# A change to a kernel

A Trainium2 kernel in raw Bass. Each change is traced through the code before it is run; then its result is given, and at the end why.

## The inputs

From the reference program:

~~~python
D_MODEL = 1024
BATCH = 1
SEQ = 256
DEPTH = 1
DEC_BATCH = 1
DEC_SEQ = 1024
PAST_LEN = 256
GRID_W = 64
D_MIX = D_MODEL
D_ATTN = D_MIX // 2
D_HYENA = D_MIX - D_ATTN
HEAD_DIM = 64
N_HEADS = D_ATTN // HEAD_DIM
WIN_ROWS = 8
WIN_COLS = 16
Q_COLS = 16
K_COLS = Q_COLS + WIN_COLS
Q_BLOCK = 128
HYENA_ORDER = 2
SHORT_CONV = 3
FILTER_EMB = 33
FILTER_BANDS = (FILTER_EMB - 1) // 2
FILTER_HIDDEN = 64
DECAY_TARGET = 1e-2
SHORT_DECAY_PCT = 0.3
LONG_DECAY_PCT = 1.5
MOD_SHIFT = 0.05
N_EXPERTS = 16
EC_FACTOR = 2
EXPERT_FF = 2816
N_MOD = 6
EPS = 1e-6
NEG_INF = -1e30
kernel_name = 'hybrid_natten_hyena_ec_diffusion_step'
_drawn_inputs = setup_inputs
def setup_inputs(seed: int = 0) -> dict:
    key = jax.random.key(seed)
    ks = jax.random.split(key, 32)
    d = D_MODEL
    c3 = 3 * D_HYENA
    def nrm(k, shape, scale):
        return scale * jax.random.normal(k, shape, jnp.float32)
    return {
        'x_prompt': nrm(ks[0], (BATCH, SEQ, d), 1.0),
        'x_sample': nrm(ks[1], (DEC_BATCH, DEC_SEQ, d), 1.0),
        'cache_k': nrm(ks[2], (DEC_BATCH, DEPTH, N_HEADS, PAST_LEN, HEAD_DIM), 1.0),
        'cache_v': nrm(ks[3], (DEC_BATCH, DEPTH, N_HEADS, PAST_LEN, HEAD_DIM), 1.0),
        'c': nrm(ks[4], (DEC_BATCH, d), 1.0),
        'c_ctx': nrm(ks[5], (d,), 1.0),
        'norm1_g': 1.0 + nrm(ks[6], (DEPTH, d), 0.01),
        'norm2_g': 1.0 + nrm(ks[7], (DEPTH, d), 0.01),
        'w_ada': nrm(ks[8], (DEPTH, d, N_MOD * d), 0.5 * d ** -0.5),
        'b_ada': nrm(ks[9], (DEPTH, N_MOD * d), 0.02),
        'w_in': nrm(ks[10], (DEPTH, d, 3 * D_ATTN + c3), d ** -0.5),
        'w_out': nrm(ks[11], (DEPTH, D_MIX, d), D_MIX ** -0.5),
        'out_g_attn': 1.0 + nrm(ks[12], (DEPTH, D_ATTN), 0.01),
        'out_g_hyena': 1.0 + nrm(ks[13], (DEPTH, D_HYENA), 0.01),
        'rpb': nrm(ks[14], (DEPTH, N_HEADS, 2 * WIN_ROWS - 1, 2 * WIN_COLS - 1), 0.5),
        'conv_w': nrm(ks[15], (DEPTH, SHORT_CONV, c3), SHORT_CONV ** -0.5),
        'conv_b': nrm(ks[16], (DEPTH, c3), 0.02),
        'filt_w1': nrm(ks[17], (DEPTH, FILTER_EMB, FILTER_HIDDEN), FILTER_EMB ** -0.5),
        'filt_b1': nrm(ks[18], (DEPTH, FILTER_HIDDEN), 0.5),
        'filt_w2': nrm(ks[19], (DEPTH, FILTER_HIDDEN, FILTER_HIDDEN), FILTER_HIDDEN ** -0.5),
        'filt_b2': nrm(ks[20], (DEPTH, FILTER_HIDDEN), 0.5),
        'filt_w3': nrm(ks[21], (DEPTH, FILTER_HIDDEN, 2 * HYENA_ORDER * D_HYENA), FILTER_HIDDEN ** -0.5),
        'filt_freq': 1.0 + nrm(ks[22], (DEPTH, FILTER_HIDDEN), 0.01),
        'hyena_bias': nrm(ks[23], (DEPTH, HYENA_ORDER, D_HYENA), 0.5),
        'w_router': nrm(ks[24], (DEPTH, d, N_EXPERTS), d ** -0.5),
        'w1': nrm(ks[25], (DEPTH, N_EXPERTS, d, EXPERT_FF), d ** -0.5),
        'w3': nrm(ks[26], (DEPTH, N_EXPERTS, d, EXPERT_FF), d ** -0.5),
        'w2': nrm(ks[27], (DEPTH, N_EXPERTS, EXPERT_FF, d), EXPERT_FF ** -0.5),
        'final_g': 1.0 + nrm(ks[28], (d,), 0.01),
    }
def setup_inputs(seed=0):
    import zlib
    import numpy as np
    out = dict(_drawn_inputs(seed))
    spreads = {}
    factors = {'norm1_g': 5.763,
     'norm2_g': 8.0,
     'out_g_attn': 8.0,
     'out_g_hyena': 8.0,
     'conv_b': 5.477,
     'filt_freq': 8.0,
     'final_g': 5.471}
    for name, (base, spread) in spreads.items():
        noise = np.random.default_rng([zlib.crc32(name.encode()), seed]).standard_normal(out[name].shape)
        drawn = base * np.exp(spread * noise) if base else spread * noise
        out[name] = __import__('jax').numpy.asarray(drawn.astype(out[name].dtype))
    for name, factor in factors.items():
        out[name] = (out[name] * factor).astype(out[name].dtype)
    return out
~~~

## The kernel

This version passes the check below. Parts that the changes do not touch are left out, as marked.

~~~python
from contextlib import ExitStack
import numpy as np
import concourse.bass as bass
from concourse import mybir
F32 = mybir.dt.float32
F32R = mybir.dt.float32r
U32 = mybir.dt.uint32
ALU = mybir.AluOpType
ACT = mybir.ActivationFunctionType
AX = mybir.AxisListType
D = 1024
KT = D // 128
TP, TS = 256, 1024
T = TP + TS
NTT = T // 128
DA = DH = 512
NH, HD = 8, 64
GW, WR, WC = 64, 8, 16
QC, KC = 16, 32
KR = 12
NWIN = KR * KC
NCTX = 256
NE, FF = 16, 2816
FT = FF // 128
CAP_S, CAP_P = 2 * TS // NE, 2 * TP // NE
CAP = CAP_S + CAP_P
NQ = 128 // CAP_P
EPS = 1e-6
NEG = -1e30
CH = 1024
NF = 20
class Phase:
    def __init__(self, nc, name):
        self.nc, self.name, self.stack, self.sems = nc, name, ExitStack(), []
    def __enter__(self):
        return self
# ... lines 37 to 43 stand in the diff
        return self.stack.enter_context(self.nc.psum_tensor(f"{self.name}_{name}", shape, dt))
    def sem(self, name):
        self.sems.append(self.nc.alloc_semaphore(f"{self.name}_{name}"))
        return self.sems[-1]
    def block(self):
        return self.stack.enter_context(self.nc.Block())
class Chain:
    def __init__(self, eng, sem, base=0):
        self.eng, self.sem, self.n, self.base = eng, sem, 0, base
    def __call__(self, ins):
        ins.then_inc(self.sem, 1)
        self.n += 1
        self.eng.wait_ge(self.sem, self.base + self.n)
class Stream:
    def __init__(self, ph, nr, ns, used, per=1):
        self.nr, self.ns, self.used, self.per = nr, ns, used, per
        self.raw = ph.sb("raw", [128, nr, CH])
        self.hi = ph.sb("hi", [128, ns, CH], F32R)
        self.lo = ph.sb("lo", [128, ns, CH], F32R)
        self.landed = [ph.sem(f"raw_landed{i}") for i in range(nr)]
        self.hi_done = ph.sem("hi_done")
        self.lo_done = ph.sem("lo_done")
    def start_pe(self, pe):
        pe.sem_inc(self.used, self.ns * self.per)
    def start_dve(self, dve):
        dve.sem_inc(self.lo_done, self.nr)
    def load(self, sp, base, c, src):
        sp.wait_ge(self.lo_done, base + c + 1)
        sp.dma_start(self.raw[:, c % self.nr, :], src).then_inc(self.landed[c % self.nr], 16)
    def split_hi(self, act, laps, base, c):
        act.wait_ge(self.landed[c % self.nr], (laps + c // self.nr) * 16 + 16)
        act.wait_ge(self.used, (base + c + 1) * self.per)
        act.activation(self.hi[:, c % self.ns, :], self.raw[:, c % self.nr, :], ACT.Copy).then_inc(self.hi_done, 1)
    def split_lo(self, dve, base, c):
        dve.wait_ge(self.hi_done, base + c + 1)
        dve.tensor_tensor(self.lo[:, c % self.ns, :], self.raw[:, c % self.nr, :],
                          self.hi[:, c % self.ns, :].bitcast(F32), ALU.subtract).then_inc(self.lo_done, 1)
    def ready(self, pe, base, c):
        pe.wait_ge(self.lo_done, base + c + 1 + self.nr)
    def tile(self, part, c, j, n=128):
        return part[:, c % self.ns, j * n:(j + 1) * n]
VD = NH * (HD + 1)
PRE = 6
QK_ORDER = [0, 4] + list(range(8, NF)) + [1, 5, 2, 6, 3, 7]
class Carry:
    def __init__(self, nc, keep):
        self.tiles = keep.enter_context(nc.sbuf_tensor("carry_tiles", [128, PRE * D], F32))
        self.q0, self.k0 = self.tiles[:, 0:T], self.tiles[:, T:2 * T]
        self.ck0 = self.tiles[:, 2 * T:2 * T + NCTX]
        self.bias0 = self.tiles[:, 2 * T + NCTX:2 * T + NCTX + 8 * NWIN]
        self.s_head, self.s_vw = nc.alloc_semaphore("carry_head_landed"), nc.alloc_semaphore("carry_vw_landed")
        self.u = self.tiles[:, 0:4 * T].rearrange("p (c t) -> p c t", c=4)
        self.basis_p = self.tiles[:, 4 * T:4 * T + CH]
        self.s_u, self.s_bp = nc.alloc_semaphore("carry_u_landed"), nc.alloc_semaphore("carry_basis_landed")
    def mixing(self, nc, keep):
        self.wide = keep.enter_context(nc.sbuf_tensor("carry_wide", [128, 8 * CH], F32R))
        self.flex = keep.enter_context(nc.sbuf_tensor("carry_flex", [128, 11 * DH], F32))
    def at(self, f):
        return self.flex[:, f * T:(f + 1) * T]
    def windows(self, nc, keep):
        self.vw = keep.enter_context(nc.sbuf_tensor("carry_vw", [128, 4, 4, VD], F32))
def head_loads(eng, a, g, h, q, k, ck, sem):
    row = h * HD
    for half in (slice(0, 64), slice(64, 128)):
        eng.dma_start(q[half], g["QKH"][row:row + HD, :]).then_inc(sem, 16)
        eng.dma_start(k[half], g["QKH"][DA + row:DA + row + HD, :]).then_inc(sem, 16)
        eng.dma_start(ck[half], a["cache_kT"][row:row + HD, :]).then_inc(sem, 16)
def projection(nc, a, g, carry):
    NS, NR, NV = 4, 3, 4
    GRP = [(0, 2), (2, 4), (6, 4)]
    BLK = [(0, 512), (512, 512), (1024, 256)]
    with Phase(nc, "proj") as ph:
        s_mm = ph.sem("mm")
        st = Stream(ph, NR, NS, s_mm, 3)
        M0 = 3 * (NS + NV)
        xrest = ph.sb("xr", [128, NTT - PRE, D])
        hh = ph.sb("hh", [128, KT, T], F32R)
        hl = ph.sb("hl", [128, KT, T], F32R)
        vstage = ph.sb("vstage", [128, 2, NH, HD + 1])
        ss = ph.sb("ss", [128, NTT])
        rr = ph.sb("rr", [128, NTT])
        r2 = ph.sb("r2", [128, NTT])
        root = ph.sb("root", [128, NTT])
        bank = [ph.ps(f"bank{i}", [128, 512]) for i in range(8)]
        s_x = [ph.sem(f"x_landed{i}") for i in range(NTT)]
        s_ss, s_sq, s_r, s_xs, s_xn = ph.sem("ss"), ph.sem("sqrt"), ph.sem("recip"), ph.sem("rstd_steps"), ph.sem("x_normed")
        s_tr, s_h, s_hh, s_hl = ph.sem("tr"), ph.sem("h"), ph.sem("hh"), ph.sem("hl")
        s_evd, s_eva = ph.sem("ev_dve"), ph.sem("ev_act")
# ... lines 132 to 430 left out
def attention(nc, a, g, carry):
    NT = NH * NTT
    HV = HD + 1
    with Phase(nc, "attn") as ph:
# ... lines 435 to 736 left out
def filters(nc, a, g, carry):
# ... lines 738 to 752 left out
    with Phase(nc, "filt") as ph:
# ... lines 754 to 1305 left out
def hyena(nc, a, g, carry):
# ... lines 1307 to 1310 left out
    with Phase(nc, "hy") as ph:
# ... lines 1312 to 1648 left out
def mix_and_route(nc, a, g, carry):
# ... lines 1650 to 1653 left out
    with Phase(nc, "mix") as ph:
# ... lines 1655 to 2106 left out
def experts(nc, a, g):
# ... lines 2108 to 2121 left out
    with Phase(nc, "exp") as ph:
# ... lines 2123 to 2571 left out
        v = (np.sin(th) if kind == "sin" else np.cos(th)).reshape(MT, 128, 128)
        tiles += list(v)
    n = -(-len(tiles) // 8)
    tiles += [np.zeros((128, 128))] * (n * 8 - len(tiles))
    kb = np.stack(tiles).reshape(n, 8, 128, 128).transpose(0, 2, 1, 3).reshape(n, 128, CH)
    rowf = np.full((128, 3), 1.0 / L)
    rowf[0, 0] = 0.5 / L
    c = lambda v: np.ascontiguousarray(v, dtype=f32)
    return {f"z_{s}": c(z), f"win_{s}": c(wd), f"wmid_{s}": c(win[2 * M:2 * M + 1]), f"kbasis_{s}": c(kb), f"rowf_{s}": c(rowf)}
def rounded(v):
    return ((v.view(np.uint32) + np.uint32(0x800)) & np.uint32(0xFFFFF000)).view(np.float32)
def convolution_constants(s, L):
    M, MT = L // 2, L // 256
    x = np.arange(M)[:, None] + 0.5
    fwd, inv = [], []
    for j in range(2 * MT):
        par, f = divmod(j, MT)
        fr = 2.0 * (f * 128 + np.arange(128)) + par
        for kind in range(2):
            fk = fr.copy()
            if kind == 1 and j == 0:
                fk[0] = L
            th = np.pi * fk[None, :] * x / L
            v = np.sin(th) if kind else np.cos(th)
            fwd += list(v.reshape(MT, 128, 128))
            inv.append(v.T)
    if MT == 4:
        f = np.stack(fwd).reshape(8, 8, 128, 128).transpose(0, 2, 1, 3).reshape(8, 128, CH)
        halves = [2 * j + (j // MT if even else 1 - j // MT) for even in (True, False) for j in range(2 * MT)]
        v = np.stack([inv[x] for x in halves]).reshape(8, 2, 128, M).transpose(0, 2, 1, 3).reshape(8, 128, CH)
        b = np.concatenate([f, v])
    else:
        b = np.stack(fwd + inv).transpose(1, 0, 2).reshape(1, 128, CH)
    b = np.ascontiguousarray(b, dtype=np.float32)
    if MT == 4:
        hi = rounded(b)
        b = np.stack([hi, rounded(b - hi)], 1)
    return {f"basis_{s}": b}
def relative_bias(rpb):
    qi = np.arange(128)
    ki = np.arange(NWIN)
    out = np.full((NH, 128, 8, NWIN), NEG, np.float32)
    for half in range(2):
        for j in range(4):
            r, col = half * 8 + qi // QC, j * QC + qi % QC
            kr, kc = half * 4 + ki // KC, BLK_START[j] + ki % KC
            rs = np.clip(r - WR // 2, 0, TS // GW - WR)[:, None]
            ws = np.clip(col - WC // 2, 0, GW - WC)[:, None]
            ok = (kr[None] >= rs) & (kr[None] < rs + WR) & (kc[None] >= ws) & (kc[None] < ws + WC)
            dr = np.clip(kr[None] - r[:, None] + WR - 1, 0, 2 * WR - 2)
            dc = np.clip(kc[None] - col[:, None] + WC - 1, 0, 2 * WC - 2)
            t = out[:, :, half * 4 + j, :]
            t[:, ok] = rpb[:, dr[ok], dc[ok]]
    return out.reshape(NH * 128, 8 * NWIN)
def build(nc, a):
    def dram(name, shape):
        return nc.dram_tensor(name, shape, F32, kind="Internal").ap()
    g = {
        "MODR": dram("modulation_rows", [2, 6 * D]), "GMODR": dram("gain_rows", [2, 2 * D]),
        "QKH": dram("features", [NF * 128, T]), "V": dram("values", [T, VD]),
        "Kp": dram("spectrum_p", [2, 2, 3, 128, DH]), "Ks": dram("spectrum_s", [2, 8, 3, 128, DH]),
        "MIXT": dram("mixed", [DA, T]), "SS": dram("square_sums", [NTT, 128]), "X": dram("residual", [T, D]), "H2": dram("hidden_rows", [T, D]),
    }
    with ExitStack() as keep:
        for name, shape, dt in (("mod", [128, 48, 2], F32), ("gmod", [128, 2, 16], F32), ("gains", [128, 32], F32),
                                ("ident", [128, 128], F32), ("ones", [128, 128], F32), ("aff", [128, NTT, NE], F32), ("ssa", [128, NTT], F32),
                                ("pick", [128, TS // 2 + 2 * CAP_S], F32),
                                ("gate_s", [128, NE], F32), ("gate_q", [128, NE], F32),
                                ("rows_s", [128, NE], U32), ("rows_q", [128, NE], U32)):
            g[name] = keep.enter_context(nc.sbuf_tensor(f"g_{name}", shape, dt))
        pick = g["pick"][0:80, :]
        g["affT"], g["val"], g["idx"] = pick[:, 0:TS // 2], pick[:, TS // 2:TS // 2 + CAP_S], pick[:, TS // 2 + CAP_S:].bitcast(U32)
        with ExitStack() as between:
            carry = Carry(nc, between)
            filters(nc, a, g, carry)
            with ExitStack() as heads:
                carry.windows(nc, heads)
                projection(nc, a, g, carry)
                attention(nc, a, g, carry)
            carry.mixing(nc, between)
            hyena(nc, a, g, carry)
            mix_and_route(nc, a, g, carry)
        experts(nc, a, g)
def kernel(**inputs):
    import concourse.bacc as bacc
    from concourse.bass_utils import run_bass_kernel_spmd
    arrays = {f"in_{n}": v for n, v in arrange({n: np.asarray(v) for n, v in inputs.items()}).items()}
    outputs = {"y": (T, D), "state_kT": (DA, TP), "state_v": (TP, DA)}
    nc = bacc.Bacc("TRN2", target_bir_lowering=False, num_devices=1)
    a = {n[3:]: nc.dram_tensor(n, v.shape, F32, kind="ExternalInput").ap() for n, v in arrays.items()}
    for n, shape in outputs.items():
        a[n] = nc.dram_tensor(f"out_{n}", shape, F32, kind="ExternalOutput").ap()
    build(nc, a)
    res = run_bass_kernel_spmd(nc, [arrays], core_ids=[0]).results[0]
    y = res["out_y"]
    state_k = res["out_state_kT"].reshape(1, 1, NH, HD, TP).transpose(0, 1, 2, 4, 3)
    state_v = res["out_state_v"].reshape(1, 1, TP, NH, HD).transpose(0, 1, 3, 2, 4)
    return y[None, :TP], y[None, TP:], np.ascontiguousarray(state_k), np.ascontiguousarray(state_v)
~~~

## The check

Each version is built for the chip and then run in the instruction-level simulator with its race detector on. The run must end, and the outputs must be finite and agree with the reference within bounds. A version can fail by a data race, a semaphore race, a deadlock, NaN or inf, wrong values, a read of memory that it has not written, or a refusal by the build. The simulator fills memory that was never written with NaN and refuses most reads of bytes that still belong to an earlier tile.

## Change 1, to the kernel above

~~~diff
--- before.py
+++ after.py
@@ -37,7 +37,6 @@
     def __exit__(self, *exc):
         self.stack.__exit__(*exc)
         self.nc.clear_and_free_semaphores(self.sems)
-        self.nc.all_engine_barrier()
     def sb(self, name, shape, dt=F32):
         return self.stack.enter_context(self.nc.sbuf_tensor(f"{self.name}_{name}", shape, dt))
     def ps(self, name, shape, dt=F32):
~~~

### Trace

1. The diff has one hunk. In `Phase.__exit__` it deletes `self.nc.all_engine_barrier()`, which stood after `self.nc.clear_and_free_semaphores(self.sems)`. It changes no buffer, bank, shape or index. It touches every semaphore made through `Phase.sem`, at the boundary after each of the phases "filt", "proj", "attn", "hy", "mix" and "exp".

2. Exit order. `self.stack.__exit__(*exc)` unwinds in reverse: the Block, if entered last, closes before the tensors are released. The clear is issued next. In the passing version the barrier came third and held each engine until the clear was done. After the change the order is block end, clear, then the next phase's instructions.

3. Which waits went with the removed line? The barrier had two possible jobs: separating the old phase's SBUF and PSUM use from the next phase's, and separating the clear from the next phase's increments and waits. If the Block's end joins the engines, the first job survives. The code of `Block` is not printed, so memory safety stays open here. The second job lies after the Block's end in program order, so no join there can do it.

4. Do the semaphore numbers come back? `Phase.sem` calls `nc.alloc_semaphore`, and exit both clears and frees the list. The next phase allocates again from the freed set. In the printed lines "proj" alone takes 10 for `s_x`, 5 in the `s_ss` line, 4 in the `s_tr` line, 2 for evictions, 1 for `s_mm`, and 5 in `Stream` (three `raw_landed`, `hi_done`, `lo_done`), so 27. The core has 256 hardware semaphores, of which some are reserved. The six phases might not exhaust them, but freed numbers are available at once, and the reason for clearing them is that the next owner counts from zero.

5. Does the next phase rely on zero? `start_pe` does `pe.sem_inc(self.used, self.ns * self.per)`: in "proj", 4 * 3 = 12. `start_dve` does `dve.sem_inc(self.lo_done, self.nr)`: 3. `load` at c=0 waits `lo_done >= 1`, and `split_hi` at c=0 waits `used >= 3`. Chunk 3 waits `lo_done >= 4` and `used >= 12`; chunk 4 waits `used >= 15`. All of them are absolute counts from zero.

6. Can such an increment run before the clear? The Trainium skill's architecture overview says that each engine has its own instruction stream and that they synchronize only through semaphores. The clear runs on some issuing engine, whose name is not printed. TensorE's `sem_inc` of 12 and VectorE's of 3 are on two different engines, so at least one is foreign to a single clearing engine. Nothing printed between the clear and these increments makes the foreign engine wait.

7. Case A, clear late: VectorE adds 3 to a recycled number, then the clear zeroes it. `load` at c=0 waits for 1, but `lo_done` next rises only after a split, which needs the load. That ring would stop. Case B, wait early: an old value left by the previous phase, for instance a landed count of 16 or more, satisfies `act.wait_ge(self.landed[...], 16)` before the DMA lands, so ScalarE would read stale `raw`. Either way the clear is unordered with an increment and a wait.

8. Could something else close it? `Carry` semaphores (`carry_head_landed` and the rest) come directly from `nc.alloc_semaphore`, are not in `self.sems`, and are not cleared here; they carry no ordering from the clear. Could entry to the next Block join the engines? `block()` only enters `self.nc.Block()`, and the raw form described is per-engine bodies with explicit waits; no entry join is shown. Could the clear contain its own trailing join? No printed line shows one, and the explicit barrier directly after it supplied that order. This stays a residual doubt, not a closing line.

9. Last boundary. After "exp" no phase follows in `build`, so a late clear there meets no new owner. The five earlier boundaries remain, the first being "filt" to "proj".

10. Weighing. The unordered clear against the next phase's increments and waits on recycled semaphores exists at the first boundary on every schedule, as an absent order. The hang of case A and the stale read of case B need particular timing and come after it. A memory race at the boundary depends on the Block's end, which is not printed. With the race detector on, the forecast is a semaphore race between the clear and the following phase's use. A pass would need a join hidden in the clear or in Block entry.

Verdict before the run: it fails with a semaphore race (chance of passing: 10 in 100).

### Result

The version failed with a semaphore race.

~~~text
SemaphoreRace: SP (I-1813) waits for semaphore $109 proj_lo_done >= 1 but is not ordered after Pool (I-1808) (cleared it to 0), which can make it false again: on hardware the wait may pass before that, after it, or never.
~~~

## Trying a fix

Steps 5 to 7 found this fault. `load` in "proj" is SP's I-1813, waiting for `proj_lo_done >= 1` on semaphore $109; the clear is Pool's I-1808. Repair needs order from Pool's clear to the other four engines before reuse, without the full barrier; `Phase.__exit__` serves every boundary.

~~~diff
--- before.py
+++ after.py
@@ -36,6 +36,10 @@
         return self
     def __exit__(self, *exc):
+        cleared = self.nc.alloc_semaphore(f"{self.name}_cleared")
         self.stack.__exit__(*exc)
         self.nc.clear_and_free_semaphores(self.sems)
+        self.nc.gpsimd.sem_inc(cleared, 1)
+        for eng in (self.nc.tensor, self.nc.vector, self.nc.scalar, self.nc.sync):
+            eng.wait_ge(cleared, 1)
     def sb(self, name, shape, dt=F32):
         return self.stack.enter_context(self.nc.sbuf_tensor(f"{self.name}_{name}", shape, dt))
~~~

Pool clears, then adds 1 to `cleared`; the other four engines wait for that 1 before any increment or wait of the next phase. `cleared` is allocated while the old numbers are still held and is never in `self.sems`, so no clear touches it. Six phases keep six extra semaphores. The risks are that total, a refusal of these calls outside a Block, and a clear whose completion a following Pool increment does not cover. Chance of passing: 82 in 100.

The patched version passed the check.

The run confirms that Pool's increment of `cleared` after the clear, with a wait on each of the other four engines, is enough order for the check; the patched version was not run on a chip. It cures the fault. It gives up part of the change: four engines still stop at every boundary until Pool has cleared, while Pool waits for none of them. The wait after "exp" guards no later phase.

## Why change 1 failed

The deciding rule, that a wait of the next phase must be ordered after the previous phase's clear that can undo it, comes from the message. The Trainium skill's architecture overview adds that engines synchronize only through semaphores. Before the change, `self.nc.all_engine_barrier()` directly after the clear supplied that order.

A run on a chip could go wrong too: a late clear could erase the 3 and stop the loads, or an early wait could pass on an old value (not run).

The trace in hindsight. Steps 4 to 7 decided it, and their counts hold: 27 printed semaphores in "proj", and starting increments of 12 and 3. The message names Pool as the clearing engine, so both increments in step 6 are foreign to it. It also settles step 8: neither the clear nor Block entry supplied the order. The memory doubt of step 3 rested on the unprinted `Block`. The patched version only releases the other engines after Pool and gathers none of them, so the Block end likely joins them in the simulator.

To carry over. When a barrier after a semaphore clear-and-free is removed, check whether the next phase can receive the same numbers, and whether each of its waits and increments is ordered after the clear on the clearing engine.
